# Moving the up-projection of the retrieved PEER experts onto the TensorEngine, with a rebalancing of SBUF and PSUM slots and of the dense path's activation lead

A Trainium2 kernel in Tile, reviewed for correctness before it was run.

## The reference

~~~python
import math
import jax, jax.numpy as jnp
from jax import lax
import numpy as np
D_MODEL = 1024
BATCH = 1
SEQ = 512
DEPTH = 1
EPS = 1e-6
POOL_WINDOWS = (2, 4, 8, 16)
POOL_GROUPS = 4
POOL_WIDTH = D_MODEL // 2
POOL_GROUP_DIM = POOL_WIDTH // POOL_GROUPS
DN_HEADS = 8
DN_HEAD_DIM = 128
DN_WIDTH = DN_HEADS * DN_HEAD_DIM
CONV_WIDTH = 4
CHUNK = 64
PEER_HEADS = 8
N_KEYS = 128
N_EXPERTS = N_KEYS * N_KEYS
PEER_TOPK = 16
PEER_HALF = 128
PEER_QUERY_DIM = 2 * PEER_HALF
PEER_BLOCK = 64
SPLIT_POINTS = (
    POOL_WIDTH,
    POOL_WIDTH + 3 * DN_WIDTH,
    POOL_WIDTH + 4 * DN_WIDTH,
    POOL_WIDTH + 4 * DN_WIDTH + DN_HEADS,
    POOL_WIDTH + 4 * DN_WIDTH + 2 * DN_HEADS,
    POOL_WIDTH + 4 * DN_WIDTH + 2 * DN_HEADS + D_MODEL,
)
IN_COLS = POOL_WIDTH + 4 * DN_WIDTH + 2 * DN_HEADS + 2 * D_MODEL
kernel_name = "hybrid_pool_deltanet_peer_block"
def rmsnorm(x, w):
    xf = x.astype(jnp.float32)
    y = xf * lax.rsqrt(jnp.mean(xf * xf, axis=-1, keepdims=True) + EPS)
    return (y * w.astype(jnp.float32)).astype(x.dtype)
def l2norm(x):
    return x * lax.rsqrt(jnp.sum(x * x, axis=-1, keepdims=True) + EPS)
def pool_mixer(xa, pool_w, pool_scale):
    b, s, _ = xa.shape
    xf = xa.astype(jnp.float32)
    csum = jnp.cumsum(xf, axis=1)
    count = jnp.arange(1, s + 1, dtype=jnp.float32)[None, :, None]
    groups = []
    for g, win in enumerate(POOL_WINDOWS):
        sl = slice(g * POOL_GROUP_DIM, (g + 1) * POOL_GROUP_DIM)
        c = csum[..., sl]
        c_lag = jnp.pad(c, ((0, 0), (win, 0), (0, 0)))[:, :s]
        mean = (c - c_lag) / jnp.minimum(count, float(win))
        groups.append(mean - xf[..., sl])
    pooled = jnp.stack(groups, axis=2)
    y = jnp.einsum("bsgc,gcd->bsgd", pooled, pool_w.astype(jnp.float32))
    y = y.reshape(b, s, POOL_WIDTH) * pool_scale.astype(jnp.float32)
    return y.astype(xa.dtype)
def causal_dwconv(x, w):
    s = x.shape[1]
    k = w.shape[0]
    xp = jnp.pad(x, ((0, 0), (k - 1, 0), (0, 0)))
    y = xp[:, 0:s] * w[0]
    for j in range(1, k):
        y = y + xp[:, j:j + s] * w[j]
    return y
def gated_delta_rule(q, k, v, g, beta):
    b, h, s, dk = q.shape
    dv = v.shape[-1]
    nc = s // CHUNK
    q = q * (dk ** -0.5)
    k_beta = k * beta[..., None]
    v_beta = v * beta[..., None]
    def chunks(t):
        return t.reshape(b, h, nc, CHUNK, t.shape[-1])
    q, k, k_beta, v_beta = chunks(q), chunks(k), chunks(k_beta), chunks(v_beta)
    gc = jnp.cumsum(g.reshape(b, h, nc, CHUNK), axis=-1)
    tril = jnp.tril(jnp.ones((CHUNK, CHUNK), dtype=bool))
    strict = jnp.tril(jnp.ones((CHUNK, CHUNK), dtype=bool), -1)
    diff = gc[..., :, None] - gc[..., None, :]
    decay = jnp.where(tril, jnp.exp(jnp.where(tril, diff, 0.0)), 0.0)
    lower = jnp.where(strict, jnp.einsum("bhnid,bhnjd->bhnij", k_beta, k) * decay, 0.0)
    eye = jnp.eye(CHUNK, dtype=jnp.float32)
    t_inv = lax.linalg.triangular_solve(eye + lower, jnp.broadcast_to(eye, lower.shape),
                                        left_side=True, lower=True, unit_diagonal=True)
    u = jnp.einsum("bhnij,bhnjd->bhnid", t_inv, v_beta)
    w = jnp.einsum("bhnij,bhnjd->bhnid", t_inv, k_beta * jnp.exp(gc)[..., None])
    attn = jnp.where(tril, jnp.einsum("bhnid,bhnjd->bhnij", q, k) * decay, 0.0)
    def step(state, inp):
        q_i, k_i, u_i, w_i, a_i, g_i = inp
        v_new = u_i - jnp.einsum("bhcd,bhde->bhce", w_i, state)
        o = (jnp.einsum("bhcd,bhde->bhce", q_i * jnp.exp(g_i)[..., None], state)
             + jnp.einsum("bhij,bhje->bhie", a_i, v_new))
        g_last = g_i[..., -1]
        k_dec = k_i * jnp.exp(g_last[..., None] - g_i)[..., None]
        state = state * jnp.exp(g_last)[..., None, None] + jnp.einsum("bhcd,bhce->bhde", k_dec, v_new)
        return state, o
    xs = tuple(jnp.moveaxis(t, 2, 0) for t in (q, k, u, w, attn, gc))
    state0 = jnp.zeros((b, h, dk, dv), dtype=jnp.float32)
    _, o = lax.scan(step, state0, xs)
    return jnp.moveaxis(o, 0, 2).reshape(b, h, s, dv)
def deltanet_branch(qkv, z, beta_logit, a_logit, conv_w, a_log, dt_bias, dn_norm_w):
    b, s, _ = qkv.shape
    out_dtype = qkv.dtype
    f32 = jnp.float32
    qkv = jax.nn.silu(causal_dwconv(qkv.astype(f32), conv_w.astype(f32)))
    q, k, v = jnp.split(qkv, 3, axis=-1)
    def heads(t):
        return t.reshape(b, s, DN_HEADS, DN_HEAD_DIM).transpose(0, 2, 1, 3)
    q = l2norm(heads(q))
    k = l2norm(heads(k))
    v = heads(v)
    beta = jax.nn.sigmoid(beta_logit.astype(f32)).transpose(0, 2, 1)
    g = (-jnp.exp(a_log.astype(f32))
         * jax.nn.softplus(a_logit.astype(f32) + dt_bias.astype(f32))).transpose(0, 2, 1)
    o = gated_delta_rule(q, k, v, g, beta).transpose(0, 2, 1, 3)
    zf = z.astype(f32).reshape(b, s, DN_HEADS, DN_HEAD_DIM)
    o = rmsnorm(o, dn_norm_w) * jax.nn.silu(zf)
    return o.reshape(b, s, DN_WIDTH).astype(out_dtype)
def peer_ffn(x, w_query, keys_1, keys_2, expert_down, expert_up):
    b, s, d = x.shape
    f32 = jnp.float32
    q = (x @ w_query).astype(f32).reshape(b, s, PEER_HEADS, 2, PEER_HALF)
    s1 = jnp.einsum("bshc,hkc->bshk", q[..., 0, :], keys_1.astype(f32))
    s2 = jnp.einsum("bshc,hkc->bshk", q[..., 1, :], keys_2.astype(f32))
    v1, i1 = lax.top_k(s1, PEER_TOPK)
    v2, i2 = lax.top_k(s2, PEER_TOPK)
    cand_score = (v1[..., :, None] + v2[..., None, :]).reshape(b, s, PEER_HEADS, PEER_TOPK * PEER_TOPK)
    cand_idx = (i1[..., :, None] * N_KEYS + i2[..., None, :]).reshape(b, s, PEER_HEADS, PEER_TOPK * PEER_TOPK)
    top_score, pos = lax.top_k(cand_score, PEER_TOPK)
    experts = jnp.take_along_axis(cand_idx, pos, axis=-1)
    gates = jax.nn.softmax(top_score, axis=-1)
    nb = s // PEER_BLOCK
    xb = x.reshape(b, nb, PEER_BLOCK, d).transpose(1, 0, 2, 3)
    eb = experts.reshape(b, nb, PEER_BLOCK, PEER_HEADS, PEER_TOPK).transpose(1, 0, 2, 3, 4)
    gb = gates.reshape(b, nb, PEER_BLOCK, PEER_HEADS, PEER_TOPK).transpose(1, 0, 2, 3, 4)
    def block(args):
        xi, ei, gi = args
        u = jnp.take(expert_down, ei, axis=0)
        act = jax.nn.gelu(jnp.einsum("btd,bthkd->bthk", xi, u).astype(f32), approximate=False)
        vv = jnp.take(expert_up, ei, axis=0)
        return jnp.einsum("bthk,bthkd->btd", (gi * act).astype(x.dtype), vv)
    y = lax.map(block, (xb, eb, gb))
    return y.transpose(1, 0, 2, 3).reshape(b, s, d)
def setup_inputs(seed: int = 0) -> dict:
    key = jax.random.key(seed)
    ks = jax.random.split(key, 20)
    f32 = jnp.float32
    def nrm(k, shape, scale):
        return scale * jax.random.normal(k, shape, f32)
    def gain(k, shape):
        return 1.0 + 0.05 * jax.random.normal(k, shape, f32)
    dt = jnp.exp(jax.random.uniform(ks[7], (DEPTH, DN_HEADS), f32, math.log(1e-3), math.log(1e-1)))
    dt_bias = dt + jnp.log(-jnp.expm1(-dt))
    a_log = jnp.log(jax.random.uniform(ks[8], (DEPTH, DN_HEADS), f32, 1.0, 16.0))
    return {
        "x": jax.random.normal(ks[0], (BATCH, SEQ, D_MODEL), f32),
        "mix_norm_w": gain(ks[1], (DEPTH, D_MODEL)),
        "w_in": nrm(ks[2], (DEPTH, D_MODEL, IN_COLS), D_MODEL ** -0.5),
        "pool_w": nrm(ks[3], (DEPTH, POOL_GROUPS, POOL_GROUP_DIM, POOL_GROUP_DIM), POOL_GROUP_DIM ** -0.5),
        "pool_scale": 1.0 + 0.1 * jax.random.normal(ks[4], (DEPTH, POOL_WIDTH), f32),
        "conv_w": nrm(ks[5], (DEPTH, CONV_WIDTH, 3 * DN_WIDTH), CONV_WIDTH ** -0.5),
        "a_log": a_log,
        "dt_bias": dt_bias,
        "dn_norm_w": gain(ks[6], (DEPTH, DN_HEAD_DIM)),
        "w_pool_up": nrm(ks[9], (DEPTH, POOL_WIDTH, D_MODEL), POOL_WIDTH ** -0.5),
        "w_dn_up": nrm(ks[10], (DEPTH, DN_WIDTH, D_MODEL), DN_WIDTH ** -0.5),
        "w_mix_out": nrm(ks[11], (DEPTH, D_MODEL, D_MODEL), D_MODEL ** -0.5),
        "ffn_norm_w": gain(ks[12], (DEPTH, D_MODEL)),
        "peer_w_query": nrm(ks[13], (DEPTH, D_MODEL, PEER_HEADS * PEER_QUERY_DIM), D_MODEL ** -0.5),
        "peer_keys_1": nrm(ks[14], (DEPTH, PEER_HEADS, N_KEYS, PEER_HALF), PEER_HALF ** -0.5),
        "peer_keys_2": nrm(ks[15], (DEPTH, PEER_HEADS, N_KEYS, PEER_HALF), PEER_HALF ** -0.5),
        "peer_down": nrm(ks[16], (DEPTH, N_EXPERTS, D_MODEL), D_MODEL ** -0.5),
        "peer_up": nrm(ks[17], (DEPTH, N_EXPERTS, D_MODEL), PEER_HEADS ** -0.5),
        "final_norm_w": gain(ks[18], (D_MODEL,)),
    }
def reference(x, mix_norm_w, w_in, pool_w, pool_scale, conv_w, a_log, dt_bias, dn_norm_w,
              w_pool_up, w_dn_up, w_mix_out, ffn_norm_w, peer_w_query, peer_keys_1,
              peer_keys_2, peer_down, peer_up, final_norm_w):
    h = x
    for l in range(DEPTH):
        xn = rmsnorm(h, mix_norm_w[l])
        proj = xn @ w_in[l]
        xa, qkv, z, beta_logit, a_logit, gate_a, gate_b = jnp.split(proj, SPLIT_POINTS, axis=-1)
        y_a = pool_mixer(xa, pool_w[l], pool_scale[l]) @ w_pool_up[l]
        y_b = deltanet_branch(qkv, z, beta_logit, a_logit, conv_w[l], a_log[l], dt_bias[l],
                              dn_norm_w[l]) @ w_dn_up[l]
        merged = jax.nn.sigmoid(gate_a) * y_a + jax.nn.sigmoid(gate_b) * y_b
        h = h + merged @ w_mix_out[l]
        h = h + peer_ffn(rmsnorm(h, ffn_norm_w[l]), peer_w_query[l], peer_keys_1[l],
                         peer_keys_2[l], peer_down[l], peer_up[l])
    return rmsnorm(h, final_norm_w)
_drawn_inputs = setup_inputs
def setup_inputs(seed=0):
    import zlib
    import numpy as np
    out = dict(_drawn_inputs(seed))
    spreads = {}
    factors = {}
    for name, (base, spread) in spreads.items():
        noise = np.random.default_rng([zlib.crc32(name.encode()), seed]).standard_normal(out[name].shape)
        drawn = base * np.exp(spread * noise) if base else spread * noise
        out[name] = __import__('jax').numpy.asarray(drawn.astype(out[name].dtype))
    for name, factor in factors.items():
        out[name] = (out[name] * factor).astype(out[name].dtype)
    return out
~~~

## The kernel before

This version passed the check below.

Parts that the change does not touch are left out, as marked.

~~~python
import heapq
import math
from contextlib import ExitStack
import numpy as np
import concourse.bass as bass
import concourse.tile as tile
from concourse import mybir
from concourse._compat import with_exitstack
F32 = mybir.dt.float32
F32R = mybir.dt.float32r
BF16 = mybir.dt.bfloat16
I32 = mybir.dt.int32
U32 = mybir.dt.uint32
AF = mybir.ActivationFunctionType
ALU = mybir.AluOpType
AX = mybir.AxisListType
PSUM = bass.MemoryType.PSUM
P = 128
D = 1024
KD = D // P
H = 8
S = 512
TOPK = 16
NKEYS = 128
EPS = 1e-6
NEG = -1.0e30
GROUP = 16
PIECE = 16
PASSES = {0: (0, 64, 3, 0, 6), 48: (64, 64, 3, 8, 10)}
GLEAD = (60.0, -1.0)
AHEAD = 4
RUN = 20
HOTS = 4
TAIL = 80
SKEW = 12
EVERY = 6
N0 = PASSES[0][1]
FREE = 20
TAPS = (3,)
FROM_ACT = 8
ONACT = "vkqs"
WHOLE = ()
SHARED = ((1, 1, 1, 1, 1, 1, 1, 1), (0, 0, 0, 0, 0, 0, 0, 0))
BIASES = (1, 0.8, 0.6, -0.2, 1.5)
VTS = (0.0, 10.0, 150.0)
FETCH = 149.0
MOVE = 151.0
LATE = 120.0
FILL = False
SEGMENTS = ((0, 128), (128, 384))
TB = 256
TMAX = 384
class Slot:
    def __init__(self, tag, shape, dtype, psum):
        self.tag, self.shape, self.dtype, self.psum = tag, list(shape), dtype, psum
        self.words = math.prod(self.shape[1:]) * (1 if dtype == BF16 else 2) // 2
        self.arr = np.empty(self.shape, np.float32)
        self.addr = self.arr.__array_interface__["data"][0]
        self.users, self.first, self.place, self.phys = set(), None, None, None
        self.writes, self.reads, self.last = [], [], []
    def base(self):
        ap = self.phys[:self.shape[0], self.place:self.place + self.words]
        if self.dtype != F32:
            ap = ap.bitcast(self.dtype)
        dims = "abcd"[:len(self.shape) - 1]
# ... lines 66 to 69 left out
class View:
    def __init__(self, slot, arr, chain, dtype):
        self.slot, self.arr, self.chain, self.dtype = slot, arr, chain, dtype
    @property
    def shape(self):
        return list(self.arr.shape)
    def _next(self, arr, step, dtype=None):
        return View(self.slot, arr, self.chain + (step,), dtype or self.dtype)
    def __getitem__(self, key):
        return self._next(self.arr[key], lambda ap: ap[key])
# ... lines 80 to 113 left out
    def region(self):
        size = 2 if self.dtype == BF16 else 4
        row = math.prod(self.slot.shape[1:]) * size
        off = (self.arr.__array_interface__["data"][0] - self.slot.addr) // 4 * size % row
        return off, off + sum((n - 1) * st // 4 * size for n, st in zip(self.arr.shape[1:], self.arr.strides[1:])) + size
    def real(self):
        ap = self.slot.base()
        for step in self.chain:
            ap = step(ap)
        return ap
class IndexBy:
    def __init__(self, view):
        self.view = view
class Tag:
    def __init__(self, name, pool, words, units):
        self.name, self.pool, self.words, self.units = name, pool, words, units
        self.queue, self.taken = [], 0
        self.free_at = [0.0] * units
        self.waiting, self.head = {}, 0
    def need(self, s):
        return -(-s.words // self.words)
class Order:
    LAT = dict(tensor=0.26, vector=0.15, scalar=0.16, gpsimd=0.2, sync=0.1)
    FROM = dict(tensor=0.07, gpsimd=-0.07)
    OWN = dict(tensor=0.0, vector=0.127, scalar=0.14, gpsimd=0.1)
    WINDOW = 4.096 / 1.2
    DMA_LAT = 1.0
    SWITCH = 1.3
    HOLD = 12.0
    ENGINES = ("tensor", "vector", "scalar", "gpsimd", "sync")
    def __init__(self, tc):
        self.tc, self.nc = tc, tc.nc
        self.ops, self.tags, self.slots = [], [], []
        self.vt, self.after, self.bias = 0.0, (), 0.0
        for name in self.ENGINES:
            setattr(self, name, _Engine(self, name))
    def tag(self, name, pool, words, units, psum=False):
        t = Tag(name, pool, words, units)
        self.tags.append(t)
        def tile(shape, dtype=F32, at=None):
            s = Slot(t, shape, dtype, psum)
            s.at = at
            assert t.need(s) <= units, name
            self.slots.append(s)
            return View(s, s.arr, (), dtype)
        return tile
    def either(self, *calls):
        self.record([(eng, meth, args, kw) for eng, meth, args, kw in calls])
    def record(self, calls):
        idx = len(self.ops)
        outs, ins = [], []
        eng, meth, args, kw = calls[0]
        for k, v in list(enumerate(args)) + list(kw.items()):
            if isinstance(v, IndexBy):
                v = v.view
            if isinstance(v, View):
                (outs if k in (0, "out", "accum_out") else ins).append(v)
        deps, turn, new = set(self.after), set(), []
        for v, wr in [(a, False) for a in ins] + [(a, True) for a in outs]:
            s = v.slot
            lo, hi = v.region()
            if s.first is None:
                assert wr
                s.first, s.pos = idx, len(s.tag.queue)
                new.append(s)
                s.tag.queue.append(s)
            elif s.first != idx:
                deps.add(s.first)
            deps.update(e[2] for e in s.writes if e[0] < hi and lo < e[1] and e[2] != idx)
            if s.psum:
                turn.update(d for d in s.last if d != idx)
                s.last = [idx]
            if wr:
                deps.update(e[2] for e in s.reads if e[0] < hi and lo < e[1] and e[2] != idx)
                s.writes = [e for e in s.writes if not (lo <= e[0] and e[1] <= hi)]
                s.reads = [e for e in s.reads if not (lo <= e[0] and e[1] <= hi)]
                s.writes.append((lo, hi, idx))
            else:
                s.reads.append((lo, hi, idx))
            s.users.add(idx)
        deps.discard(idx)
        costs = [self._cost(*c, outs, ins) for c in calls]
        turn -= deps
        self.ops.append((calls, deps | turn, new, costs, self.vt, self.bias, turn))
        return idx
    def _cost(self, eng, meth, args, kw, outs, ins):
        def free(v):
            return math.prod(v.shape[1:])
        if "dma" in meth:
            v = (outs + ins)[0]
            return free(v) * v.shape[0] * (2 if v.dtype == BF16 else 4) / 360e3, "dma"
        n = free(outs[0])
        psum = any(a.slot.psum for a in outs + ins)
        scalars = sum(free(a) == 1 for a in ins)
        if eng == "tensor":
            c = free(args[2])
            if meth == "transpose":
                return 0.107, None
            wide = args[2].dtype == BF16 or (args[2].dtype == F32R and c >= 256)
            if c <= 64 and not wide:
                return 0.107 + c / 1200.0, "load"
            return max((1 if wide else 4) * c / 2400.0, 0.0125) + 0.001, None
        if eng == "scalar":
            fn = kw.get("func") or (args[2] if len(args) > 2 else None)
            sets = {AF.Silu: "silu", AF.Sigmoid: "sig", AF.Exp: "exp", AF.Ln: "ln", AF.Gelu: "gelu"}
            return (0.052 if ins[0].slot.psum else 0.094) + 0.06 * scalars + 0.833e-3 * n, sets.get(fn)
        if eng == "gpsimd":
            if kw.get("op") == ALU.pow:
                return 0.3 + 0.165 * n, None
            return 0.148 + 2.104e-3 * n, None
        m = max([n] + [free(a) for a in ins])
        if meth == "reciprocal":
            return 0.06 + 6.2e-3 * n, None
        f = 0.5 if not psum and meth in ("tensor_copy", "tensor_scalar", "memset") else 1.0
        return (m * f + 64) / 960.0 + 0.06 * scalars * (n > 1), None
    def schedule(self):
# ... lines 230 to 234 left out
        for i, op in enumerate(ops):
            for d in op[1]:
                succ[d].append(i)
        for s in self.slots:
            s.left = len(s.users)
            for i in s.users:
                used[i].append(s)
        for t in self.tags:
            if not t.queue:
# ... lines 244 to 263 left out
        order, chosen = [], [0] * n
        def find(t, s, at):
            need = t.need(s)
            if need == 1:
# ... lines 268 to 279 left out
        def offer(i):
            at, got = ready[i], []
            ok = True
            for s in ops[i][2]:
                t = s.tag
                k = find(t, s, at) if may(t, s) else None
                if k is None:
                    ok = False
                    t.waiting[i] = True
                    break
                need = t.need(s)
# ... lines 291 to 405 left out
    def issue(self):
        order, chosen = self.schedule()
        for t in self.tags:
            phys = t.pool.tile([P, t.words * t.units], F32, name=t.name)
            for s in t.queue:
                s.phys = phys
        def real(v):
            if isinstance(v, View):
                return v.real()
            if isinstance(v, IndexBy):
                return bass.IndirectOffsetOnAxis(ap=v.view.real(), axis=0)
            return v
        before = {}
        keep = mybir.DependencyInfo(mybir.DependencyClass.NoSync, mybir.DependencyReason.DATA)
        for i in order:
            eng, meth, args, kw = self.ops[i][0][chosen[i] if len(self.ops[i][0]) > 1 else 0]
            ins = getattr(getattr(self.nc, eng), meth)(*(real(a) for a in args), **{k: real(a) for k, a in kw.items()})
            if eng in before:
                self.tc.add_manual_dep(ins.ins, before[eng], keep, reason="order")
            before[eng] = ins.ins.name
class _Engine:
    def __init__(self, order, name):
        self._order, self._name = order, name
    def __getattr__(self, meth):
        return lambda *args, **kw: self._order.record([(self._name, meth, args, kw)])
def bc(ap, n):
    return ap[:, :, None].to_broadcast([ap.shape[0], ap.shape[1], n])
@with_exitstack
def block_kernel(ctx: ExitStack, tc: tile.TileContext, x, win, wbd, poolw, wpu, wdn, wmo, wq, down, up, downt,
                 mixn, pscale, convw, alog, dtb, dnn, ffnw, ffnc, finw, out):
    nc = Order(tc)
    sb = ctx.enter_context(tc.tile_pool(name="sb", bufs=1))
    pp = ctx.enter_context(tc.tile_pool(name="pp", bufs=1, space=PSUM))
    bank = nc.tag("bank", pp, 512, 8, psum=True)
    pair = nc.tag("pair", sb, 256, 48)
    xwide = nc.tag("xwide", sb, 2 * TMAX, 8)
    acts = nc.tag("acts", sb, TB, AHEAD)
    parts = nc.tag("parts", sb, TB, 4)
    quads = nc.tag("quad", sb, 512, 18)
    scr = nc.tag("scr", sb, 512, 6)
    sel = nc.tag("sel", sb, P, 8)
    small = nc.tag("small", sb, 24, 24)
    wraw = nc.tag("wraw", sb, D, 4)
    whi = nc.tag("whi", sb, 512, 3)
    wlo = nc.tag("wlo", sb, 512, 3)
    rows = nc.tag("rows", sb, D, 4)
    hbuf = nc.tag("hbuf", sb, D, 2)
    xbuf = nc.tag("xbuf", sb, D, 2)
    keep = nc.tag("keep", sb, P, 6)
    def const(shape, dtype=F32):
        n = math.prod(shape[1:]) // (2 if dtype == BF16 else 1)
        return nc.tag(f"c{len(nc.tags)}", sb, n, 1)(shape, dtype)
    def psum():
        return bank([P, 512])
    def psum4():
        return bank([P, 4, P])
    def quad():
        return quads([P, 4, P])
    def pairs(n, T):
        tiles = [pair([P, 2, T]) for _ in range(n // 2)]
        return [t[:, i, :] for t in tiles for i in range(2)]
    def sml(n):
        return small([P, n])
    def copy(dst, src):
        nc.either(("scalar", "copy", (dst, src), {}), ("vector", "tensor_copy", (dst, src), {}))
    def sub(dst, a, b):
        nc.either(("vector", "tensor_tensor", (dst, a, b), dict(op=ALU.subtract)),
                  ("gpsimd", "tensor_tensor", (dst, a, b), dict(op=ALU.subtract)))
    def split(src, dst):
        copy(dst[0], src)
        if len(dst) == 1:
            return
        hi, lo = dst
        if src.slot.psum:
            nc.vector.tensor_tensor(lo, src, hi.bitcast(F32), op=ALU.subtract)
        else:
            sub(lo, src, hi.bitcast(F32))
    jp = const([P, P], I32)
    nc.gpsimd.iota(jp, pattern=[[1, P]], base=0, channel_multiplier=-1)
    ident = const([P, P])
    nc.vector.tensor_scalar(ident, jp, 0.0, None, op0=ALU.is_equal)
    times = [const([P, P], BF16) for _ in range(2)]
    for t, m in zip(times, (float(NKEYS), 1.0)):
        nc.vector.tensor_scalar(t, ident, m, None, op0=ALU.mult)
    tri = const([P, P])
    nc.vector.tensor_scalar(tri, jp, 0.0, None, op0=ALU.is_ge)
    negm = const([P, P])
    nc.vector.tensor_scalar(negm, jp, 0.0, NEG, op0=ALU.is_gt, op1=ALU.mult)
    ones = const([P, P])
    nc.vector.memset(ones, 1.0)
    mhalf = const([P, 8])
    nc.vector.memset(mhalf, -0.5)
    epsc = const([P, 1])
    nc.vector.memset(epsc, EPS)
    lnsc = const([P, 1])
    nc.vector.memset(lnsc, -0.5 * math.log(128.0))
    rowi = scr([P, P], I32)
    nc.gpsimd.iota(rowi, pattern=[[1, P]], base=0, channel_multiplier=0)
    pari = scr([P, P], I32)
    nc.gpsimd.iota(pari, pattern=[[0, P]], base=0, channel_multiplier=1)
    rowf = const([P, P])
    nc.vector.tensor_copy(rowf, rowi)
    nrow = const([P, P])
    nc.vector.tensor_scalar(nrow, rowi, -1.0, None, op0=ALU.mult)
    masks = []
    for lv in range(7):
        s = 1 << lv
        a, b, mf, bf = scr([P, P], I32), scr([P, P], I32), scr([P, P]), scr([P, P])
        nc.vector.tensor_scalar(a, rowi, lv + 1, None, op0=ALU.logical_shift_right)
        nc.vector.tensor_scalar(b, pari, lv + 1, None, op0=ALU.logical_shift_right)
        nc.vector.tensor_tensor(mf, a, b, op=ALU.is_equal)
        nc.vector.tensor_scalar(b, pari, lv, 1, op0=ALU.logical_shift_right, op1=ALU.bitwise_and)
        nc.vector.tensor_scalar(bf, b, 0.0, None, op0=ALU.is_equal)
        m = const([P, P // (2 * s), s])
        nc.vector.tensor_tensor(m, mf.rearrange("p (b r s) -> p b r s", r=2, s=s)[:, :, 1, :],
                                bf.rearrange("p (b r s) -> p b r s", r=2, s=s)[:, :, 1, :], op=ALU.mult)
        masks.append(m)
    cnt = const([P, TOPK])
    for t in range(TOPK):
        nc.gpsimd.memset(cnt[:, t:t + 1], 1.0 / (t + 1))
    def row_ap(ap, n):
        return bass.AP(tensor=ap.tensor, offset=ap.offset, ap=[[0, P], [1, n]])
    def load(ap, shape):
        t = const(shape)
        nc.sync.dma_start(t, ap)
        return t
    def load_row(ap, tag=wraw):
        t = tag([P, D])
        nc.sync.dma_start(t, row_ap(ap, D))
# ... lines 535 to 538 left out
    dtb_t = load(row_ap(dtb, H), [P, H])
    dnn_t = load(dnn, [P, 1])
    mixn_t = load(mixn, [P, KD])
    ffnc_t = load(ffnc, [P, KD])
    pscale_t = load(pscale, [P, 4])
    nA = const([P, H])
    nc.scalar.activation(nA, alog_t, AF.Exp)
    qhalo = const([P, 24, 3])
    nc.vector.memset(qhalo, 0.0)
    phalo = const([P, 4, 16])
    nc.vector.memset(phalo, 0.0)
    state = [None, None]
    def wload(ap, n, exact=False):
        raw = wraw([P, D])
        nc.sync.dma_start(raw, ap)
        step = D // n
        if exact:
            return [(raw[:, i * step:(i + 1) * step],) for i in range(n)]
        res = []
        for q in range(2):
            hi, lo = whi([P, 512], F32R), wlo([P, 512], F32R)
            split(raw[:, q * 512:(q + 1) * 512], (hi, lo))
            res += [(hi[:, i * step:(i + 1) * step], lo[:, i * step:(i + 1) * step]) for i in range(n // 2)]
        return res
    def mm(dst, terms, first=True, last=True):
        parts = [(a[u], b[v]) for a, b in terms
                 for u, v in (((0, 0),) if len(a) == 1 else ((0, 0), (1, 0), (0, 1)))]
        for i, (a, b) in enumerate(parts):
            nc.tensor.matmul(dst, a, b, start=first and i == 0, stop=last and i == len(parts) - 1)
    def rstd_of(ss, n, scale):
        ms, r = sml(n), sml(n)
        nc.vector.tensor_scalar(ms, ss, scale, EPS, op0=ALU.mult, op1=ALU.add)
        nc.gpsimd.tensor_tensor(out=r, in0=ms, in1=mhalf[:, :n], op=ALU.pow)
        return r
    def normed(dst, src, w_row):
        ss = sml(1)
        nc.scalar.activation(dst, src, AF.Square, accum_out=ss)
        rs = rstd_of(ss, 1, 1.0 / D)
        nc.vector.scalar_tensor_tensor(dst, src, rs, w_row, op0=ALU.mult, op1=ALU.mult)
    def scaled(dst, src):
        ss = sml(1)
        nc.scalar.activation(dst, src, AF.Square, accum_out=ss)
        rs = rstd_of(ss, 1, 1.0 / D)
        nc.either(("scalar", "activation", (dst, src, AF.Copy), dict(scale=rs)),
                  ("vector", "tensor_scalar", (dst, src, rs, None), dict(op0=ALU.mult)))
    def to_channel(src, dsts, j, w=None):
        sl = slice(j * P, (j + 1) * P)
        for q in range(2):
# ... lines 587 to 589 left out
            if w is None:
                for part in range(len(dsts[0])):
                    for k in range(2):
                        ts = [t[:, :, sl] for t in dsts[2 * q + k]]
                        if part == 0:
                            copy(ts[0], pt[:, 2 * k:2 * k + 2, :])
                        else:
                            nc.vector.tensor_tensor(ts[1], pt[:, 2 * k:2 * k + 2, :], ts[0].bitcast(F32),
                                                    op=ALU.subtract)
                continue
            for part in range(len(dsts[0])):
                for k in range(4):
                    at = w[:, 4 * q + k:4 * q + k + 1]
                    ts = [t[:, k % 2, sl] for t in dsts[2 * q + k // 2]]
                    if part == 0:
                        nc.either(("scalar", "activation", (ts[0], pt[:, k, :], AF.Copy), dict(scale=at)),
                                  ("vector", "tensor_scalar", (ts[0], pt[:, k, :], at, None), dict(op0=ALU.mult)))
                    else:
                        nc.vector.scalar_tensor_tensor(ts[1], pt[:, k, :], at, ts[0].bitcast(F32),
                                                       op0=ALU.mult, op1=ALU.subtract)
    def wide(T, exact):
        if exact:
            return [(pair([P, 2, T]),) for _ in range(KD // 2)]
        return [(xwide([P, 2, T], F32R), xwide([P, 2, T], F32R)) for _ in range(KD // 2)]
    def narrow(tiles):
        return [tuple(t[:, i, :] for t in ts) for ts in tiles for i in range(2)]
    def segment(t0, T):
        NT = T // P
        exact = T < 256
        last = t0 + T == S
        xw = wide(T, exact)
        xnT = narrow(xw)
        for j in range(NT):
            xt, xs = rows([P, D]), rows([P, D])
            nc.sync.dma_start(xt, x[t0 + j * P:t0 + (j + 1) * P, :])
            scaled(xs, xt)
            to_channel(xs, xw, j, mixn_t)
        def proj(tl):
            w = wload(win[tl], KD, exact)
            pt = psum()[:, :T]
            mm(pt, [(w[k], xnT[k]) for k in range(KD)])
            return pt
        beta, gcs, gls = [], [], []
        def gates_of(j):
            pt = psum()
            sl = slice(j * P, (j + 1) * P)
            for k in range(KD):
                for u, part in enumerate(xnT[k]):
                    part = part[:, sl] if exact else part[:, sl].bitcast(F32)
                    nc.tensor.matmul(pt[:, :16], part, wbd_t[:, k, :],
                                     start=(k == 0 and u == 0), stop=(k == KD - 1 and u == len(xnT[k]) - 1))
            eb, eb1, be, av, ab, ea, ln, sp, g = (sml(8) for _ in range(9))
            nc.scalar.activation(eb, pt[:, 0:8], AF.Exp, scale=-1.0)
            nc.vector.tensor_scalar(eb1, eb, 1.0, None, op0=ALU.add)
            nc.vector.reciprocal(be, eb1)
            nc.vector.tensor_tensor(av, pt[:, 8:16], dtb_t, op=ALU.add)
            nc.scalar.activation(ab, av, AF.Abs)
            nc.scalar.activation(ea, ab, AF.Exp, scale=-1.0)
            nc.scalar.activation(ln, ea, AF.Ln, bias=1.0)
            nc.vector.scalar_tensor_tensor(sp, av, 0.0, ln, op0=ALU.max, op1=ALU.add)
            nc.vector.scalar_tensor_tensor(g, sp, -1.0, nA, op0=ALU.mult, op1=ALU.mult)
            pg = psum()
            nc.tensor.matmul(pg[:, 0:8], tri, g, start=True, stop=True)
            nc.tensor.matmul(pg[:, 8:16], ones, g, start=True, stop=True)
            gc = sml(16)
# ... lines 655 to 774 left out
    def finish_tokens(t0, T, mg, exact, late=False):
        NT = T // P
# ... lines 777 to 808 left out
        VI = [quads([P, 2, 16, TOPK]) for _ in range(NT)]
# ... lines 810 to 844 left out
    def select(V, I, slots):
# ... lines 846 to 849 left out
        for q in range(2):
            cd = quads([P, 4, 112])
            hs = slice(4 * q, 4 * q + 4)
            for off, a, na, nb in ((0, 0, 4, 16), (64, 4, 12, 4)):
                dst = cd[:, :, off:off + na * nb].rearrange("p h (a b) -> p h a b", b=nb)
                args = (dst, Vh[:, hs, 0, a:a + na][:, :, :, None].to_broadcast([P, 4, na, nb]),
                        Vh[:, hs, 1, :nb][:, :, None, :].to_broadcast([P, 4, na, nb]))
                nc.either(*((eng, "tensor_tensor", args, dict(op=ALU.add)) for eng in ("vector", "gpsimd")))
            for h in range(4):
                top16(cd[:, h, :], ts[:, 4 * q + h, :], tp[:, 4 * q + h, :])
        s4, s2, ab, bb = sel([P, P], U32), sel([P, P], U32), sel([P, P]), sel([P, P])
        tpf = tp.rearrange("p h k -> p (h k)")
        nc.vector.tensor_scalar(s4, tpf, 4, None, op0=ALU.logical_shift_right)
        nc.vector.tensor_scalar(s2, tpf, 2, None, op0=ALU.logical_shift_right)
        nc.vector.scalar_tensor_tensor(ab, s2, -12.0, s4, op0=ALU.add, op1=ALU.max)
        nc.vector.tensor_scalar(bb, ab, 4.0, 48.0, op0=ALU.mult, op1=ALU.add)
        nc.vector.scalar_tensor_tensor(bb, ab, 16.0, bb, op0=ALU.mult, op1=ALU.min)
        nc.vector.tensor_tensor(bb, tpf, bb, op=ALU.subtract)
        hits = []
        for s, at in enumerate((ab, bb)):
            oh = quads([P, TOPK, P], BF16)
            ah = at.rearrange("p (h k) -> p h k", k=TOPK)
            for k in range(TOPK):
                nc.vector.scalar_tensor_tensor(oh[:, k, :].rearrange("p (h k) -> p h k", k=TOPK), ah, float(k),
                                               If[:, :, s, k:k + 1].to_broadcast([P, 8, TOPK]),
                                               op0=ALU.is_equal, op1=ALU.mult)
            hits.append(oh)
        ex = sel([P, 8, TOPK])
        nc.vector.tensor_tensor(ex, ts, ts[:, :, 0:1].to_broadcast([P, 8, TOPK]), op=ALU.subtract)
        nc.scalar.activation(ex, ex, AF.Exp)
        sm8, rc = sml(8), sml(8)
        nc.vector.tensor_reduce(sm8, ex, axis=AX.X, op=ALU.add)
        nc.vector.reciprocal(rc, sm8)
        gate = keep([P, P])
        nc.vector.tensor_tensor(gate.rearrange("p (h k) -> p h k", k=TOPK), ex, bc(rc, TOPK), op=ALU.mult)
        if slots is None:
            pt, idx = psum()[:, :P], keep([P, P], I32)
            for k in range(2 * TOPK):
                nc.tensor.matmul(pt, times[k // TOPK], hits[k // TOPK][:, k % TOPK, :],
                                 start=k == 0, stop=k == 2 * TOPK - 1)
            nc.vector.tensor_copy(idx, pt)
            return idx, gate
        for s in range(2):
            pt = psum()[:, :P]
            for k in range(TOPK):
                nc.tensor.matmul(pt, hits[s][:, k, :], times[1], start=k == 0, stop=k == TOPK - 1)
            if s:
                nc.vector.tensor_scalar(slots[:, 1, :], pt, -1.0, None, op0=ALU.mult)
            else:
                copy(slots[:, 0, :], pt)
        pt = psum()[:, :P]
        nc.tensor.transpose(pt, gate, ident)
        copy(slots[:, 2, :], pt)
        return None
    def finish(j, h, dst, tag):
        nc.after = (len(nc.ops) - 1,)
        finw_t = load_row(finw, tag)
        nc.after = ()
        normed(dst, h, finw_t)
        nc.sync.dma_start(out[j * P:(j + 1) * P, :], dst)
    def retrieve(j, idx, gate, x2, h):
        act, co, shared = keep([P, P]), keep([P, P]), SHARED[j]
        def gather(table, e):
            row = rows([P, D])
            vt, nc.vt = nc.vt, FETCH
            nc.gpsimd.indirect_dma_start(out=row, out_offset=None, in_=table, in_offset=IndexBy(idx[:, e:e + 1]))
            nc.vt = vt
            return row
        def spread(b):
            sl = slice(b * GROUP, (b + 1) * GROUP)
            ge = sml(GROUP)
            nc.scalar.activation(ge, act[:, sl], AF.Gelu)
            nc.vector.tensor_tensor(co[:, sl], ge, gate[:, sl], op=ALU.mult)
            for e in range(b * GROUP, (b + 1) * GROUP):
                nc.vector.scalar_tensor_tensor(h, gather(up, e), co[:, e:e + 1], h, op0=ALU.mult, op1=ALU.add)
        for b in range(P // GROUP):
            for e in range(b * GROUP, (b + 1) * GROUP):
                row = gather(down, e)
                if e % GROUP * shared[b] // GROUP != (e % GROUP + 1) * shared[b] // GROUP:
                    nc.gpsimd.tensor_tensor(row, row, x2, op=ALU.mult)
                    nc.scalar.activation(row, row, AF.Copy, accum_out=act[:, e:e + 1])
                    continue
                nc.vector.tensor_tensor_reduce(out=row, in0=row, in1=x2, scale=1.0, scalar=0.0,
                                               op0=ALU.mult, op1=ALU.add, accum_out=act[:, e:e + 1])
            if b:
                spread(b - 1)
        spread(P // GROUP - 1)
        finish(j, h, x2, rows)
    def dense(bT, hs, x2w):
        NT = TB // P
        x2T = narrow(x2w)
        py = [[psum() for _ in range(2)] for _ in range(NT)]
        where = {}
        def gates_of_experts(first, N, n, place, share):
            pieces = [pair([P, TB, PIECE]) if q < n else quads([P, TB, PIECE], at=place) for q in range(N // PIECE)]
            for q, g in enumerate(pieces):
                where[first // PIECE + q] = g
            tb = 512 // N
            for t1 in range(0, TB, tb):
                pg = bank([P, tb, N])
                o1 = scr([P, tb, N])
                nc.vector.tensor_tensor(o1, rowf[:, None, first:first + N].to_broadcast([P, tb, N]),
                                        bc(bT[:, 0, t1:t1 + tb], N), op=ALU.is_equal)
                nc.either(*((eng, "tensor_tensor", (o1, o1, bc(bT[:, 2, t1:t1 + tb], N)), dict(op=ALU.mult))
                            for eng in ("vector", "gpsimd")))
                for t in range(t1, t1 + tb, HOTS):
                    o2 = scr([P, HOTS, P])
                    if t // HOTS * share // 16 != (t // HOTS + 1) * share // 16:
                        for k in range(HOTS):
                            nc.scalar.activation(o2[:, k, :], nrow, AF.Abs, scale=-1.0, bias=bT[:, 1, t + k:t + k + 1])
                        nc.scalar.activation(o2, o2, AF.Relu, scale=-1.0, bias=1.0)
                    else:
                        nc.vector.tensor_tensor(o2, nrow[:, None, :].to_broadcast([P, HOTS, P]),
                                                bc(bT[:, 1, t:t + HOTS], P), op=ALU.is_equal)
                    for k in range(HOTS):
                        nc.tensor.matmul(pg[:, t - t1 + k, :], o2[:, k, :], o1[:, t - t1 + k, :], start=True, stop=True)
                banks.append(len(nc.ops) - 1)
                for q, g in enumerate(pieces):
                    if t1 // tb % EVERY:
                        nc.scalar.copy(g[:, t1:t1 + tb, :], pg[:, :, q * PIECE:(q + 1) * PIECE])
                    else:
                        nc.vector.tensor_copy(g[:, t1:t1 + tb, :], pg[:, :, q * PIECE:(q + 1) * PIECE])
        def start():
            for j in range(NT):
                for nh in range(2):
                    nc.after = built[FROM_ACT:][:1]
                    nc.tensor.matmul(py[j][nh], ident, hs[j][:, nh * 512:(nh + 1) * 512], start=True, stop=False)
                    nc.after = ()
        def activations(e):
            w = wload(downt[e], KD)
            ph = psum()[:, :TB]
            if FREE <= e < RUN + AHEAD:
                nc.after = (banks[(e - FREE) * TB * N0 // 512 // (RUN + AHEAD - FREE)],)
            mm(ph, [(w[k], x2T[k]) for k in range(KD)])
            nc.after = ()
            if e >= RUN:
                a = acts([P, TB])
            else:
                if e % 2 == 0:
                    early.append(quads([P, 2, TB], at=8))
                a = early[-1][:, e % 2, :]
            nc.scalar.activation(a, ph, AF.Gelu)
            built.append(len(nc.ops) - 1)
            return a
        def add_up(e, a):
            whole = e in WHOLE
            ops = (a,) if whole else (parts([P, TB], F32R), parts([P, TB], F32R))
            nc.either(*((eng, "tensor_tensor", (a, a, where[e // PIECE][:, :, e % PIECE]), dict(op=ALU.mult))
                        for eng in ("vector", "gpsimd")))
            if not whole:
                split(a, ops)
            w = wload(up[e * P:(e + 1) * P, :], 2, whole)
            for nh in range(2):
                for j in range(NT):
                    sl = slice(j * P, (j + 1) * P)
                    mm(py[j][nh], [([o[:, sl] for o in ops], w[nh])], False, e == NKEYS - 1)
        ready, early, built, banks = [], [], [], []
        for e in range(NKEYS):
            if e in PASSES:
                vt, nc.vt = nc.vt, nc.vt - GLEAD[e > 0]
                bias, nc.bias = nc.bias, BIASES[4]
                gates_of_experts(*PASSES[e])
                nc.vt, nc.bias = vt, bias
            if e == TAIL:
                nc.bias = BIASES[3]
            while len(ready) < min(NKEYS, max(e, RUN) + AHEAD):
                bias, nc.bias = nc.bias, BIASES[4] if e == 0 else nc.bias
                ready.append(activations(len(ready)))
                nc.bias = bias
            if e == 0:
                start()
            add_up(e, ready[e])
        for j in range(NT):
            y = wraw([P, D])
            for nh in range(2):
                copy(y[:, nh * 512:(nh + 1) * 512], py[j][nh])
            finish((S - TB) // P + j, y, wraw([P, D]), rows)
    def times_cols(dst, src, by, kind):
        if kind in ONACT:
            for h in range(4):
                nc.scalar.activation(dst[:, h, :], src[:, h, :], AF.Copy, scale=by[:, h:h + 1])
        else:
            nc.vector.tensor_tensor(dst, src, bc(by, P), op=ALU.mult)
    def deltanet(g, ch, c, qT, kT, vT, onT, beta, gc, gl, lnr):
        sl = slice(c * P, (c + 1) * P)
        first, final = ch == 0, ch == S // P - 1
        R2, cols, kda, nb, nkb = sml(4), sml(20), sml(4), sml(4), sml(4)
        nc.vector.scalar_tensor_tensor(R2, lnr[:, 4:8], -0.5, gc, op0=ALU.mult, op1=ALU.subtract)
        rqs, rk, kd, eg, egl = (cols[:, 4 * i:4 * i + 4] for i in range(5))
        nc.scalar.activation(rqs, lnr[:, 0:4], AF.Exp, scale=-0.5, bias=lnsc)
        nc.scalar.activation(rk, lnr[:, 4:8], AF.Exp, scale=-0.5)
        nc.vector.tensor_tensor(kda, gl, R2, op=ALU.add)
        nc.scalar.activation(kd, kda, AF.Exp)
        nc.scalar.activation(eg, gc, AF.Exp)
# ... lines 1044 to 1050 left out
        E = quad()
# ... lines 1052 to 1067 left out
        TT = quad()
# ... lines 1069 to 1072 left out
        Y = scr([P, 4, 64])
# ... lines 1074 to 1076 left out
        for lv in range(1, 7):
# ... lines 1078 to 1087 left out
            Y = scr([P, 4, 64])
# ... lines 1089 to 1220 left out
def kernel(**inputs):
# ... lines 1222 to 1226 left out
    for name, a in host.items():
        arrays[f"in_{name}_dram"] = a
        args.append(nc.dram_tensor(f"in_{name}_dram", a.shape, mybir.dt.from_np(a.dtype), kind="ExternalInput").ap())
    args.append(nc.dram_tensor("out_0_dram", (S, D), F32, kind="ExternalOutput").ap())
# ... lines 1231 to 1235 left out
~~~

## The change

For the first 256 tokens the up rows are now gathered per token, with one expert per partition. They are summed by fp32 matmuls whose 32-column stationary operand is a window of a zero strip carrying one column of coefficients. Four 32-partition groups of one dedicated PSUM bank accumulate 64 tokens at a time, seeded with the residual through an identity matmul. This takes the 128 scale-and-add passes per tile off the VectorEngine. Space comes from fewer `quad`, `small` and bank slots, bf16 masks and a shorter activation lead (`RUN = 8`), and activation slots are now claimed at the first matmul.

~~~diff
--- before.py
+++ after.py
@@ -28,9 +28,9 @@
 PIECE = 16
 PASSES = {0: (0, 64, 3, 0, 6), 48: (64, 64, 3, 8, 10)}
 GLEAD = (60.0, -1.0)
 AHEAD = 4
-RUN = 20
+RUN = 8
 HOTS = 4
 TAIL = 80
 SKEW = 12
 EVERY = 6
@@ -44,13 +44,16 @@
 BIASES = (1, 0.8, 0.6, -0.2, 1.5)
 VTS = (0.0, 10.0, 150.0)
 FETCH = 149.0
 MOVE = 151.0
+UPS = -10.0
 LATE = 120.0
 FILL = False
 SEGMENTS = ((0, 128), (128, 384))
 TB = 256
 TMAX = 384
+STRIP = 32
+WAVE = 64
 class Slot:
     def __init__(self, tag, shape, dtype, psum):
         self.tag, self.shape, self.dtype, self.psum = tag, list(shape), dtype, psum
         self.words = math.prod(self.shape[1:]) * (1 if dtype == BF16 else 2) // 2
@@ -143,9 +146,9 @@
     ENGINES = ("tensor", "vector", "scalar", "gpsimd", "sync")
     def __init__(self, tc):
         self.tc, self.nc = tc, tc.nc
         self.ops, self.tags, self.slots = [], [], []
-        self.vt, self.after, self.bias = 0.0, (), 0.0
+        self.vt, self.after, self.bias, self.claim = 0.0, (), 0.0, ()
         for name in self.ENGINES:
             setattr(self, name, _Engine(self, name))
     def tag(self, name, pool, words, units, psum=False):
         t = Tag(name, pool, words, units)
@@ -190,8 +193,15 @@
                 s.writes.append((lo, hi, idx))
             else:
                 s.reads.append((lo, hi, idx))
             s.users.add(idx)
+        for v in self.claim:
+            s = v.slot
+            s.first, s.pos = idx, len(s.tag.queue)
+            new.append(s)
+            s.tag.queue.append(s)
+            s.users.add(idx)
+        self.claim = ()
         deps.discard(idx)
         costs = [self._cost(*c, outs, ins) for c in calls]
         turn -= deps
         self.ops.append((calls, deps | turn, new, costs, self.vt, self.bias, turn))
@@ -209,8 +219,10 @@
             c = free(args[2])
             if meth == "transpose":
                 return 0.107, None
             wide = args[2].dtype == BF16 or (args[2].dtype == F32R and c >= 256)
+            if free(args[1]) <= 32:
+                return c / 1200.0, None
             if c <= 64 and not wide:
                 return 0.107 + c / 1200.0, "load"
             return max((1 if wide else 4) * c / 2400.0, 0.0125) + 0.001, None
         if eng == "scalar":
@@ -435,24 +447,25 @@
                  mixn, pscale, convw, alog, dtb, dnn, ffnw, ffnc, finw, out):
     nc = Order(tc)
     sb = ctx.enter_context(tc.tile_pool(name="sb", bufs=1))
     pp = ctx.enter_context(tc.tile_pool(name="pp", bufs=1, space=PSUM))
-    bank = nc.tag("bank", pp, 512, 8, psum=True)
+    bank = nc.tag("bank", pp, 512, 7, psum=True)
+    sums = nc.tag("sums", pp, 512, 1, psum=True)
     pair = nc.tag("pair", sb, 256, 48)
     xwide = nc.tag("xwide", sb, 2 * TMAX, 8)
     acts = nc.tag("acts", sb, TB, AHEAD)
     parts = nc.tag("parts", sb, TB, 4)
-    quads = nc.tag("quad", sb, 512, 18)
+    quads = nc.tag("quad", sb, 512, 16)
     scr = nc.tag("scr", sb, 512, 6)
     sel = nc.tag("sel", sb, P, 8)
-    small = nc.tag("small", sb, 24, 24)
+    small = nc.tag("small", sb, 24, 22)
     wraw = nc.tag("wraw", sb, D, 4)
     whi = nc.tag("whi", sb, 512, 3)
     wlo = nc.tag("wlo", sb, 512, 3)
     rows = nc.tag("rows", sb, D, 4)
     hbuf = nc.tag("hbuf", sb, D, 2)
     xbuf = nc.tag("xbuf", sb, D, 2)
-    keep = nc.tag("keep", sb, P, 6)
+    keep = nc.tag("keep", sb, P, 8)
     def const(shape, dtype=F32):
         n = math.prod(shape[1:]) // (2 if dtype == BF16 else 1)
         return nc.tag(f"c{len(nc.tags)}", sb, n, 1)(shape, dtype)
     def psum():
@@ -515,9 +528,9 @@
         nc.vector.tensor_scalar(b, pari, lv + 1, None, op0=ALU.logical_shift_right)
         nc.vector.tensor_tensor(mf, a, b, op=ALU.is_equal)
         nc.vector.tensor_scalar(b, pari, lv, 1, op0=ALU.logical_shift_right, op1=ALU.bitwise_and)
         nc.vector.tensor_scalar(bf, b, 0.0, None, op0=ALU.is_equal)
-        m = const([P, P // (2 * s), s])
+        m = const([P, P // (2 * s), s], BF16)
         nc.vector.tensor_tensor(m, mf.rearrange("p (b r s) -> p b r s", r=2, s=s)[:, :, 1, :],
                                 bf.rearrange("p (b r s) -> p b r s", r=2, s=s)[:, :, 1, :], op=ALU.mult)
         masks.append(m)
     cnt = const([P, TOPK])
@@ -547,8 +560,10 @@
     nc.vector.memset(qhalo, 0.0)
     phalo = const([P, 4, 16])
     nc.vector.memset(phalo, 0.0)
     state = [None, None]
+    strip = const([P, STRIP * (STRIP + 1) - 1])
+    nc.gpsimd.memset(strip, 0.0)
     def wload(ap, n, exact=False):
         raw = wraw([P, D])
         nc.sync.dma_start(raw, ap)
         step = D // n
@@ -619,9 +634,9 @@
         last = t0 + T == S
         xw = wide(T, exact)
         xnT = narrow(xw)
         for j in range(NT):
-            xt, xs = rows([P, D]), rows([P, D])
+            xt, xs = wraw([P, D]), wraw([P, D])
             nc.sync.dma_start(xt, x[t0 + j * P:t0 + (j + 1) * P, :])
             scaled(xs, xt)
             to_channel(xs, xw, j, mixn_t)
         def proj(tl):
@@ -879,17 +894,23 @@
         nc.scalar.activation(ex, ex, AF.Exp)
         sm8, rc = sml(8), sml(8)
         nc.vector.tensor_reduce(sm8, ex, axis=AX.X, op=ALU.add)
         nc.vector.reciprocal(rc, sm8)
-        gate = keep([P, P])
+        gate = sel([P, P])
         nc.vector.tensor_tensor(gate.rearrange("p (h k) -> p h k", k=TOPK), ex, bc(rc, TOPK), op=ALU.mult)
         if slots is None:
-            pt, idx = psum()[:, :P], keep([P, P], I32)
-            for k in range(2 * TOPK):
-                nc.tensor.matmul(pt, times[k // TOPK], hits[k // TOPK][:, k % TOPK, :],
-                                 start=k == 0, stop=k == 2 * TOPK - 1)
-            nc.vector.tensor_copy(idx, pt)
-            return idx, gate
+            both = []
+            for turned in range(2):
+                pt, idx = psum()[:, :P], keep([P, P], I32)
+                for k in range(2 * TOPK):
+                    ops = (times[k // TOPK], hits[k // TOPK][:, k % TOPK, :])
+                    nc.tensor.matmul(pt, *(ops[::-1] if turned else ops), start=k == 0, stop=k == 2 * TOPK - 1)
+                nc.vector.tensor_copy(idx, pt)
+                both.append(idx)
+            pt, gateT = psum()[:, :P], keep([P, P])
+            nc.tensor.transpose(pt, gate, ident)
+            copy(gateT, pt)
+            return *both, gateT
         for s in range(2):
             pt = psum()[:, :P]
             for k in range(TOPK):
                 nc.tensor.matmul(pt, hits[s][:, k, :], times[1], start=k == 0, stop=k == TOPK - 1)
@@ -906,36 +927,53 @@
         finw_t = load_row(finw, tag)
         nc.after = ()
         normed(dst, h, finw_t)
         nc.sync.dma_start(out[j * P:(j + 1) * P, :], dst)
-    def retrieve(j, idx, gate, x2, h):
-        act, co, shared = keep([P, P]), keep([P, P]), SHARED[j]
-        def gather(table, e):
+    def retrieve(j, idx, idxT, gateT, x2, h):
+        act, shared = keep([P, P]), SHARED[j]
+        def gather(table, at):
             row = rows([P, D])
             vt, nc.vt = nc.vt, FETCH
-            nc.gpsimd.indirect_dma_start(out=row, out_offset=None, in_=table, in_offset=IndexBy(idx[:, e:e + 1]))
+            nc.gpsimd.indirect_dma_start(out=row, out_offset=None, in_=table, in_offset=IndexBy(at))
             nc.vt = vt
             return row
-        def spread(b):
-            sl = slice(b * GROUP, (b + 1) * GROUP)
-            ge = sml(GROUP)
-            nc.scalar.activation(ge, act[:, sl], AF.Gelu)
-            nc.vector.tensor_tensor(co[:, sl], ge, gate[:, sl], op=ALU.mult)
-            for e in range(b * GROUP, (b + 1) * GROUP):
-                nc.vector.scalar_tensor_tensor(h, gather(up, e), co[:, e:e + 1], h, op0=ALU.mult, op1=ALU.add)
-        for b in range(P // GROUP):
-            for e in range(b * GROUP, (b + 1) * GROUP):
-                row = gather(down, e)
-                if e % GROUP * shared[b] // GROUP != (e % GROUP + 1) * shared[b] // GROUP:
-                    nc.gpsimd.tensor_tensor(row, row, x2, op=ALU.mult)
-                    nc.scalar.activation(row, row, AF.Copy, accum_out=act[:, e:e + 1])
-                    continue
-                nc.vector.tensor_tensor_reduce(out=row, in0=row, in1=x2, scale=1.0, scalar=0.0,
-                                               op0=ALU.mult, op1=ALU.add, accum_out=act[:, e:e + 1])
-            if b:
-                spread(b - 1)
-        spread(P // GROUP - 1)
-        finish(j, h, x2, rows)
+        for e in range(P):
+            row, b = gather(down, idx[:, e:e + 1]), e // GROUP
+            if e % GROUP * shared[b] // GROUP != (e % GROUP + 1) * shared[b] // GROUP:
+                nc.gpsimd.tensor_tensor(row, row, x2, op=ALU.mult)
+                nc.scalar.activation(row, row, AF.Copy, accum_out=act[:, e:e + 1])
+                continue
+            nc.vector.tensor_tensor_reduce(out=row, in0=row, in1=x2, scale=1.0, scalar=0.0,
+                                           op0=ALU.mult, op1=ALU.add, accum_out=act[:, e:e + 1])
+        vt, nc.vt = nc.vt, UPS
+        pt, ge = psum()[:, :P], keep([P, P])
+        nc.tensor.transpose(pt, act, ident)
+        nc.scalar.activation(ge, pt, AF.Gelu)
+        diagonal = strip[:, STRIP - 1:].rearrange("p (g i s) -> p g i s", g=2, s=STRIP)[:, :, :, 0]
+        for t0 in range(0, P, WAVE):
+            acc = sums([P, 512])
+            spots = [(half, g, slice((2 * half + g) * STRIP, (2 * half + g + 1) * STRIP))
+                     for half in range(2) for g in range(2)]
+            for half, g, q in spots:
+                nc.tensor.matmul(acc[q, :], ident[:, t0 + g * STRIP:t0 + (g + 1) * STRIP],
+                                 h[:, half * 512:(half + 1) * 512], start=True, stop=False)
+            for m in range(STRIP):
+                i, s = m % (STRIP // 2), m // (STRIP // 2)
+                if i == 0:
+                    cg, gg = (v[:, t0:t0 + WAVE].rearrange("p (g s i) -> p g s i", g=2, s=2)[:, :, s, :]
+                              for v in (ge, gateT))
+                    nc.vector.tensor_tensor(diagonal, cg, gg, op=ALU.mult)
+                two = [gather(up, idxT[:, t0 + g * STRIP + m:t0 + g * STRIP + m + 1]) for g in range(2)]
+                nc.after = (len(nc.ops) - 1,)
+                for half, g, q in spots:
+                    at = STRIP - 1 + (g * (STRIP // 2) + i) * STRIP - m
+                    nc.tensor.matmul(acc[q, :], strip[:, at:at + STRIP], two[g][:, half * 512:(half + 1) * 512],
+                                     start=False, stop=m == STRIP - 1)
+                nc.after = ()
+            for half in range(2):
+                copy(x2[t0:t0 + WAVE, half * 512:(half + 1) * 512], acc[half * WAVE:(half + 1) * WAVE, :])
+        nc.vt = vt
+        finish(j, x2, h, rows)
     def dense(bT, hs, x2w):
         NT = TB // P
         x2T = narrow(x2w)
         py = [[psum() for _ in range(2)] for _ in range(NT)]
@@ -971,24 +1009,26 @@
                         nc.vector.tensor_copy(g[:, t1:t1 + tb, :], pg[:, :, q * PIECE:(q + 1) * PIECE])
         def start():
             for j in range(NT):
                 for nh in range(2):
-                    nc.after = built[FROM_ACT:][:1]
+                    nc.after = built[FROM_ACT - 1:][:1]
                     nc.tensor.matmul(py[j][nh], ident, hs[j][:, nh * 512:(nh + 1) * 512], start=True, stop=False)
                     nc.after = ()
         def activations(e):
             w = wload(downt[e], KD)
             ph = psum()[:, :TB]
+            if e >= RUN:
+                a = acts([P, TB])
+                nc.claim = (a,)
+            else:
+                if e % 2 == 0:
+                    early.append(quads([P, 2, TB], at=8))
+                    nc.claim = (early[-1],)
+                a = early[-1][:, e % 2, :]
             if FREE <= e < RUN + AHEAD:
                 nc.after = (banks[(e - FREE) * TB * N0 // 512 // (RUN + AHEAD - FREE)],)
             mm(ph, [(w[k], x2T[k]) for k in range(KD)])
             nc.after = ()
-            if e >= RUN:
-                a = acts([P, TB])
-            else:
-                if e % 2 == 0:
-                    early.append(quads([P, 2, TB], at=8))
-                a = early[-1][:, e % 2, :]
             nc.scalar.activation(a, ph, AF.Gelu)
             built.append(len(nc.ops) - 1)
             return a
         def add_up(e, a):
@@ -1015,10 +1055,10 @@
             while len(ready) < min(NKEYS, max(e, RUN) + AHEAD):
                 bias, nc.bias = nc.bias, BIASES[4] if e == 0 else nc.bias
                 ready.append(activations(len(ready)))
                 nc.bias = bias
-            if e == 0:
-                start()
+                if len(ready) == FROM_ACT:
+                    start()
             add_up(e, ready[e])
         for j in range(NT):
             y = wraw([P, D])
             for nh in range(2):
~~~

## The check

The check is the build for the chip, then a run in the instruction-level simulator with its race detector on. The run must end, and the outputs must be finite and agree with the reference within bounds. The ways it can end:

A. it passes
B. a data race: two accesses to the same memory (SBUF, PSUM or DRAM) that nothing orders, a PSUM bank conflict among them
C. a semaphore race: a wait that different increments can meet, or an increment or clear that is not ordered with a wait and can change what the wait sees
D. deadlock or hang: instructions wait on each other for ever, whether the build finds the cycle, the simulator stops, or the run times out
E. NaN or inf turns up in an output or on the way
F. wrong values: finite, but they differ from the reference by more than the check allows
G. a read of memory that was never written or still holds another tile's data, or an access out of bounds
H. the build refuses the kernel: no space, an operand or instruction that the hardware rules do not allow, or a check of the builder such as low-precision accumulation
I. the chip stops the program with an error

## The review, before the run

**Strip window.** `diagonal` sits at columns 31 + 32j, with j = g·16 + i. The stationary window starts at `at` = 31 + 32j − m, so diagonal j lands in column m and its neighbours fall at m ± 32, outside the window. `at` runs from 15 (j=0, m=16) to 1008 (j=31, m=15). The end, 1040, is inside the 1055 columns. The other columns are zero from `nc.gpsimd.memset(strip, 0.0)`.

**Reuse of the strip.** The diagonal is rewritten at m = 0 and m = 16 of each wave, while earlier matmuls may still read it. `record` holds those windows in `s.reads`, and the bounding range of `diagonal` overlaps every window. The write is therefore issued after them, and Tile sees the overlap too.

**Layout.** `ops[::-1]` gives hits.T times a diagonal, so `idxT` is [expert, token]. `gateT` and `ge` are transposed the same way. Rearranging (g s i) gives token t0 + 32g + 16s + i, which matches m = 16s + i and the gather column. Index parts up to 127 and the factor 128 are exact in bf16. `return *both, gateT` matches the new parameter order, provided the unshown caller unpacks with a star.

**Bank `acc`.** Four accumulation groups are open at once in one bank, on partitions 0, 32, 64 and 96. The Trainium skill's page "PSUM — Partial Sum Buffer" states that a starting matmul clears written-bits over the bank times the 32-partition quadrants it writes. With M = 32, each start clears only its own quadrant, so the seeds survive. The operands are plain F32, not F32R. The next wave's first write to `sums` needs the slot released by both copies.

**Evacuation.** `acc[half * WAVE:(half + 1) * WAVE, :]` holds groups g = 0, 1 of that half, i.e. tokens t0..t0+63. The partition shift is between 0 and 64, both quadrant starts. `x2` is overwritten only after every down product has read it, since the transpose needs all of `act`. `region()` ignores partitions, which adds order and never drops it. `finish(j, x2, h, rows)` writes `h` only after the seed matmuls have read it.

**Claim.** The first record after `nc.claim` is the first matmul of `mm`, because `wload` ran earlier. The Gelu write then depends on `s.first`. A live window of e..e+3 fits the four `acts` slots.

**Lead.** With RUN = 8, twelve activations precede the first add. `start()` runs once, at `len(ready) == FROM_ACT`, and `built[7]` exists. `FREE <= e < RUN + AHEAD` is 20 <= e < 12, never true, so the negative divisor is never used. Early tiles need four `quad` units from 8; the dense pieces use 0–7 and 8–15. Sixteen units suffice there.

**Space.** In bytes: strip +4220, `keep` +1024, `quad` −4096, `small` −192, masks −896. The net is about +60 per partition, plus padding. PSUM is 7 + 1 banks. `py` takes four, leaving three for `ph`, `pg` and the transposes. `keep` needs at most 4 units at once for tile 0 (`idx` is last read before `ge` is written) and 3 for tile 1, seven in all, within the eight.

**Rows.** Each token pair takes two of four units, as a double buffer. Down gathers precede up gathers in the queue. The slot policy that stops up gathers from starving down gathers is not shown, but the earlier version relied on it as well.

**Masks.** They hold exact 0 and 1 in bf16. Mixed-dtype elementwise inputs already occur (`tpf` U32 with `bb` F32).

**Numerics.** Fp32 products and PSUM sums replace fp32 adds. The zeros multiply finite rows.

**Least trust.** The matmuls into `acc[q, :]` deserve it, above all the group at partition 96. No tile position is passed, so the builder must derive column tile 96 from the output. The skill's page "TensorE: Matmul & The Clock Gate" lists 96 among the legal starts. After that come the +60 bytes and the tighter `small` and bank counts under the unshown parts of the scheduler.

A 0.63, B 0.02, C 0.01, D 0.05, E 0.02, F 0.07, G 0.03, H 0.16, I 0.01

Forecast: A

## The result

The version passed the check. It also gave the right result on a Trainium2 chip.

## Which parts matter

Each of these was run through the same check:

- the change without its part at lines 883 to 975 (from `gate = keep([P, P])`) of the kernel before: passed the check

## Why

The run with the part at lines 883 to 975 taken out passed, so the other edits hold together without it. Among them are seven `bank` slots plus one `sums` bank (unused in that run), 16 `quad` units, bf16 masks, `RUN = 8` and `nc.claim`. The full change passed too, so the new up-projection holds on top of them. No run shows why each place is safe; that comes from the code. The slips named below were not run.

**Four accumulation groups in one bank.** `acc = sums([P, 512])` is written in four pieces of 32 partitions. Each seed matmul has `start=True`, and all four come before the loop over `m`, whose matmuls use `start=False`. Each output is exactly one 32-partition quadrant, so a seed's clear does not reach the other three sums. Two groups in the same quadrant would break this on a chip: the second seed's clear would turn the first group's next matmul from an add into an overwrite, giving finite wrong values there.

**The sliding window.** `at = STRIP - 1 + (g * (STRIP // 2) + i) * STRIP - m` puts diagonal j = 16g + i into column m of a 32-column window. The diagonals are 32 apart, so a neighbour falls at m − 32 or m + 32, outside columns 0 to 31. The rest is zero from `nc.gpsimd.memset(strip, 0.0)`. A pitch below 32, or an `at` off by one, would add one token's experts to another token. The largest window ends at column 1040 of 1055.

**Reuse of the strip.** At m = 0 and m = 16 of each wave `diagonal` is written again. Its range spans columns 31 to 1023, and every window starts at 15 to 1008, so the overlap test in `record` makes the write depend on all earlier window reads. The same test makes the later reads depend on the write.

**Index layout.** `ops[::-1] if turned` swaps stationary and moving operands, so the second product is [expert, token]. `gateT` and `ge` come from transposes, so all three have experts on partitions, which the matmul contracts. Using `idx` instead of `idxT` in the up gather would give wrong rows without any error from the matmul.

**x2 and h.** The results go into `x2`, which the down products read. `nc.tensor.transpose(pt, act, ident)` reads all 128 columns of `act`, so every down product is finished before the first evacuation. `finish(j, x2, h, rows)` overwrites `h` only after the seed matmuls have read it.

**Slots.** Each tile keeps `idx`, `idxT`, `gateT`, `act` and `ge`, at most four `keep` units at once, since `idx` is last read before `ge` is written; the next tile's first three make seven, within the new count of eight. The eight early activations need four `quad` units from 8 on, and the second pass's piece takes 8 to 15, so the dense path's tiles fit in 16 units. `acts` has four units: activation 12 is recorded at e = 9, after `add_up(8)`, whose operations are the last to use activation 8. The waiter thus stands after the holder's last use in code order.

The evidence does not settle how close the numbers come to the bound, how many SBUF bytes remain, or how near the unshown slot policy comes to a deadlock.

## On a chip

The version also gave the right result on a Trainium2 chip, so a hardware result supports the pass. The check already counts a PSUM bank conflict as a data race. The Trainium skill's page "PSUM — Partial Sum Buffer" says that the bits persist across executes and kernels within a process; in the code the seed matmuls with `start=True` remove the dependence on old bits for `acc`.

## The review in hindsight

The forecast was right. The deciding steps were two closed calculations. The bank argument was settled by "With M = 32, each start clears only its own quadrant". The strip argument was settled by placing diagonal j in column m with its neighbours at m ± 32, together with the bounds 15 and 1040.

The review also followed `x2` and `h` through their swapped roles and found the orders in the `act` transpose and the seed matmuls. The `keep` count and the activation window of four were counted out.

The "Least trust" paragraph named the group at partition 96, the SBUF balance of about +60 bytes and the tighter `small` and `bank` counts under the unshown scheduler. All three held in the run; the bytes and the scheduler's policy could not be closed from the lines printed. The run without the retrieval part adds that the smaller slot counts and `RUN = 8` also hold with the old vector-based up-projection. There is no real flaw to name.

## What to carry to other kernels

When several accumulation groups share one PSUM bank, check that each start matmul covers its own 32-partition quadrants and that no two open groups that both begin with a start matmul share one, because the clear works per bank and quadrant. When a stationary operand is a window sliding over a mostly zero strip, work out the first and last window and where the neighbouring non-zero columns land, and confirm that a rewrite of the strip is ordered after every window read. When slot counts shrink beside a new algorithm, count the live tiles of each tag and check that the holder's last use comes before the waiter's first write in code order.
